# A change to a kernel

A Trainium2 kernel in raw Bass. Each change is traced through the code before it is run; then its result is given, and at the end why.

## The inputs

From the reference program:

~~~python
D_MODEL = 1024
BATCH = 1
SEQ = 512
DEPTH = 2
GRID_W = 64
CTX_LEN = 256
HEAD_DIM = 64
GROUP_W = D_MODEL // 4
A_HEADS = GROUP_W // HEAD_DIM
A_KV = A_HEADS // 2
B_HEADS = GROUP_W // HEAD_DIM
B_KV = B_HEADS // 2
F_CH = 64
F_GROUPS = GROUP_W // F_CH
R_HEADS = GROUP_W // HEAD_DIM
MIX_W = 4 * GROUP_W
Q_BLOCK = 128
WINDOW = 128
RET_CHUNK = 128
ROPE_THETA = 10000.0
FF_DIM = -(-8 * D_MODEL // (3 * 256)) * 256
ALPHA = (2.0 * DEPTH) ** 0.25
BETA = (8.0 * DEPTH) ** -0.25
NORM_EPS = 1e-6
NEG_INF = -1e30
F32 = jnp.float32
SPLITS = (A_HEADS * HEAD_DIM, A_KV * HEAD_DIM, A_KV * HEAD_DIM,
          B_HEADS * HEAD_DIM, B_KV * HEAD_DIM, B_KV * HEAD_DIM,
          F_GROUPS * F_CH,
          GROUP_W, GROUP_W, GROUP_W, GROUP_W)
SPLIT_IDX = tuple(int(i) for i in np.cumsum(SPLITS)[:-1])
IN_W = sum(SPLITS)
kernel_name = 'hybrid_parallel_group_dit_block'
_drawn_inputs = setup_inputs
def setup_inputs(seed: int = 0) -> dict:
    key = jax.random.key(seed)
    ks = jax.random.split(key, 20)
    D = D_MODEL
    def nrm(k, shape, s):
        return jax.random.normal(k, shape, F32) * s
    gamma0 = 1.0 - 2.0 ** (-5.0 - jnp.arange(R_HEADS, dtype=F32))
    decay_logit = jnp.log(gamma0 / (1.0 - gamma0))
    return {
        'x': nrm(ks[0], (BATCH, SEQ, D), 1.0),
        'c': nrm(ks[1], (BATCH, D), 1.0),
        'ctx': nrm(ks[2], (BATCH, CTX_LEN, D), 1.0),
        'c_ctx': nrm(ks[3], (D,), 1.0),
        'w_mod': nrm(ks[4], (DEPTH, D, 6 * D), 0.5 * D ** -0.5),
        'b_mod': nrm(ks[5], (DEPTH, 6 * D), 0.02),
        'w_in': nrm(ks[6], (DEPTH, D, IN_W), D ** -0.5),
        'a_q_norm': 1.0 + nrm(ks[7], (DEPTH, HEAD_DIM), 0.02),
        'a_k_norm': 1.0 + nrm(ks[8], (DEPTH, HEAD_DIM), 0.02),
        'b_sink': nrm(ks[9], (DEPTH, B_HEADS), 0.5),
        'f_mix': nrm(ks[10], (DEPTH, F_GROUPS, F_CH, F_CH), F_CH ** -0.5),
        'r_decay': decay_logit[None, None, :] + nrm(ks[11], (DEPTH, 2, R_HEADS), 0.05),
        'r_gn_w': 1.0 + nrm(ks[12], (DEPTH, GROUP_W), 0.02),
        'w_out': nrm(ks[13], (DEPTH, MIX_W, D), BETA * MIX_W ** -0.5),
        'ln1_w': 1.0 + nrm(ks[14], (DEPTH, D), 0.02),
        'ln1_b': nrm(ks[15], (DEPTH, D), 0.02),
        'w_gate_up': nrm(ks[16], (DEPTH, D, 2 * FF_DIM), D ** -0.5),
        'w_down': nrm(ks[17], (DEPTH, FF_DIM, D), BETA * FF_DIM ** -0.5),
        'ln2_w': 1.0 + nrm(ks[18], (DEPTH, D), 0.02),
        'ln2_b': nrm(ks[19], (DEPTH, D), 0.02),
    }
def setup_inputs(seed=0):
    import zlib
    import numpy as np
    out = dict(_drawn_inputs(seed))
    spreads = {}
    factors = {'ctx': 3.921,
     'c_ctx': 2.954,
     'b_mod': 5.306,
     'a_q_norm': 33.922,
     'a_k_norm': 29.09,
     'b_sink': 25.64,
     'r_gn_w': 51.831}
    for name, (base, spread) in spreads.items():
        noise = np.random.default_rng([zlib.crc32(name.encode()), seed]).standard_normal(out[name].shape)
        drawn = base * np.exp(spread * noise) if base else spread * noise
        out[name] = __import__('jax').numpy.asarray(drawn.astype(out[name].dtype))
    for name, factor in factors.items():
        out[name] = (out[name] * factor).astype(out[name].dtype)
    return out
~~~

## The kernel

This version passes the check below. Parts that the changes do not touch are left out, as marked.

~~~python
from contextlib import ExitStack
import numpy as np
import concourse.bass as bass
from concourse import mybir
ALU = mybir.AluOpType
ACT = mybir.ActivationFunctionType
F32 = mybir.dt.float32
R32 = mybir.dt.float32r
AX = mybir.AxisListType.X
P = 128
D = 1024
DEPTH = 2
CTX, SEQ = 256, 512
TOK = CTX + SEQ
NT = TOK // P
CT = CTX // P
HD = 64
FF = 2816
FC = FF // P
HALF = FC // 2
KC = D // P
GRID_W = 64
ALPHA = (2.0 * DEPTH) ** 0.25
# ... lines 24 to 28 left out
SEGMENTS = {"modA": [0] * 8, "win": [4] * 9, "modB": [0] * 8, "modG": [0] * 4, "wout": [4] * 4, "modC": [0] * 4,
            "gu0": [4] * HALF, "dn0": [4, 4, 3] * 2, "gu1": [4] * HALF, "dn1": [4, 4, 3] * 2}
MOD_BLOCKS = {"modA": [0, 1, 2, 3], "modB": [6, 7, 8, 9], "modG": [4, 5], "modC": [10, 11]}
# ... lines 32 to 41 stand in the diff
    for key in order:
        unit0[key], slot0[key], block0[key] = len(units), slots, blocks
        for n in SEGMENTS[key[1]]:
# ... lines 45 to 47 left out
            units.append((key, n, slots, mods, sent[len(units) % 2]))
        blocks += len(MOD_BLOCKS.get(key[1], ()))
    return order, unit0, slot0, block0, units
ORDER, UNIT0, SLOT0, BLOCK0, UNITS = plan()
def tables():
# ... lines 53 to 64 left out
    for name, a in (("rope_grid", grid), ("rope_seq", seq)):
        t[name] = a.reshape(SEQ // P, P, 2, HD).transpose(1, 0, 2, 3).astype(f)
# ... lines 67 to 69 left out
    a = 2 * np.pi * (np.outer(np.arange(HD), np.arange(HD)) % HD) / HD
    ch = np.zeros((P, 2, P))
    for g in range(2):
        s = slice(g * HD, g * HD + HD)
        ch[s, 0, s] = np.cos(a) / np.sqrt(HD)
        ch[s, 1, s] = -np.sin(a) / np.sqrt(HD)
# ... lines 76 to 82 left out
def build(nc, x, c, ctx_in, c_ctx, w_mod, b_mod, w_in, a_q_norm, a_k_norm, b_sink, f_mix, r_decay,
# ... lines 84 to 86 left out
    with stack:
        base = (nc.sbuf_base + 63) // 64 * 64
        at = [base]
# ... lines 90 to 98 left out
        stage = place("stage", [P, 2, 2048])
        ring_hi = place("ring_hi", [P, RING, 512], R32)
        ring_lo = place("ring_lo", [P, RING, 512], R32)
        PR = at[0]
        at[0] += 62720
        BR = at[0]
# ... lines 105 to 118 left out
        probs_T = place("probs_T", [P, 2, TOK], offset=BR + 9216)
        o_attn = place("o_attn", [P, 2, 256], offset=PR + 55296)
# ... lines 121 to 140 left out
        bc = place("bc", [P, 4, D], offset=BR)
# ... lines 142 to 145 left out
        mod_row = place("mod_row", [3, 2, 512])
        qk_w = place("qk_w", [P, 2, HD])
        st = place("st", [P, NT, 34])
        c_row = place("c_row", [2 * KC, P], offset=PR)
        c_silu = place("c_silu", [P, 2, KC])
        mod_col = place("mod_col", [P, 4, KC, 2])
# ... lines 152 to 167 left out
        sel = place("sel", [3, 2])
        assert at[0] <= nc.sbuf_usable_end, at[0]
        ps = stack.enter_context(nc.psum_tensor("ps", [P, 8, 512], F32))
        sems = {}
        def sem(*name):
            key = "_".join(str(n) for n in name)
            if key not in sems:
                sems[key] = stack.enter_context(nc.semaphore(key))
            return sems[key]
        x_in, c_in, const_in = sem("x_in"), sem("c_in"), sem("const_in")
        unit_in = [sem("unit_in", 0), sem("unit_in", 1)]
# ... lines 179 to 184 stand in the diff
            return ALL if l < DEPTH - 1 else LAT
        def block_tiles(l, b):
            return tiles_of(l) if b in (2, 4) else ALL
        def pre_count(l, b, n):
            return sum(len(block_tiles(l, a)) for a in range(b)) + n + 1
        def unit_wait(e, u):
            e.wait_ge(unit_in[u % 2], 16 * UNITS[u][4])
        def unit_release_wait(e, u):
            _, n, slots, mods, _ = UNITS[u]
            e.wait_ge(w_ready, slots) if n else e.wait_ge(mod_used, mods)
        MOD_KEYS = [(*key, i) for key in ORDER for i in range(len(MOD_BLOCKS.get(key[1], ())))]
        MOD_OUT = {}
        n_out = 0
        for key in ORDER:
            for i, _ in enumerate(MOD_BLOCKS.get(key[1], ())):
                k = 1 if key[1] in ("modA", "modB") else (2 if key[0] < DEPTH - 1 else 1)
                MOD_OUT[(*key, i)] = (n_out, k)
                n_out += k
        def mod_done(l, seg):
            n, k = MOD_OUT[(l, seg, len(MOD_BLOCKS[seg]) - 1)]
            return n + k
# ... lines 206 to 210 left out
        def win_last_slot(l, b):
            return SLOT0[(l, "win")] + (8 * b + 7 if b < 4 else 35)
        def dn_slot(l, p, j):
            return SLOT0[(l, f"dn{p // 2}")] + (p % 2) * HALF + j
        def hid_slot(p, j):
            if p < 2:
                s = (p * HALF + j) % 3
                return hs_hi[:, s, :], hs_lo[:, s, :]
            s = ((p - 2) * HALF + j) % 8
            return act_hi[:, s, :], act_lo[:, s, :]
        def hid_slot_wait(e, l, p, j):
            n, depth = (p % 2) * HALF + j, 3 if p < 2 else 8
            if n >= depth:
                m = n - depth
                e.wait_ge(ring_used, dn_slot(l, p - p % 2 + m // HALF, m % HALF) + 1)
            elif p >= 2:
                e.wait_ge(ring_used, SLOT0[(l, "dn1")])
# ... lines 228 to 239 left out
        def ret_items(l):
            items = []
            for h in range(4):
                items += [(h, s, True) for s in ALL]
# ... lines 244 to 249 stand in the diff
                if name == "scale_plus_1":
                    return 1
                if l[0] == "pre":
# ... lines 253 to 255 left out
            n_attn, n_ret, need_ctx = len(attn_items(l)), len(ret_items(l)), l < DEPTH - 1
            return {
                "win_acc": sum(blocks) - 5, "wout_acc": 2 * (nt - 1), "dn_acc": 4 * (nt - 1),
                "pre_ready": sum(blocks), "post_ready": sum(blocks[:4]), "qk_T": sum(blocks[:4]),
                "qk_read": sum(blocks[:4]), "ssq_ready": NT, "rms_sd": NT, "qkw_in": 32 if l == 0 else 64,
                "scores_ready": n_attn, "neg_ready": n_attn, "probs_ready": n_attn, "probs_T_done": n_attn,
                "probs_T_ready": n_attn, "probs_T2_ready": sum(len(i[3]) > 4 for i in attn_items(l)),
                "values_done": n_attn, "o_read": n_attn, "o_T": 2 * nt, "o_hi": 2 * nt, "o_T_lo": 2 * nt,
                "sink_in": 16, "lg_in": 16, "lg_exp": 1, "pad_zero": 1, "q_pad": n_attn, "k_pad": n_ret, "lg_ln": 1, "delta_in": 16,
# ... lines 265 to 269 left out
                "four_lo": 4 if need_ctx else 2, "norm_in": 64, "silu_ready": 2 * HALF, "hid_ready": 2 * HALF,
                "hid_hi": 4 * HALF, "hid_split": 4 * HALF, "wout_read": 2 * nt, "dn_read": 4 * nt,
            }[name]
        def need(e, name, l, n):
            before = NORMS[:NORMS.index(l)] if isinstance(l, tuple) else range(l)
            e.wait_ge(sem(name), n + sum(signals(name, k) for k in before))
        block = stack.enter_context(nc.Block())
        @block.sync
        def _(sp):
            def send(u, src):
                if u >= 2:
                    unit_release_wait(sp, u - 2)
                sp.dma_start(stage[:, u % 2, 0:src[1]].rearrange(src[2], **src[3]), src[0]).then_inc(unit_in[u % 2], 16)
# ... lines 283 to 287 left out
            for l, seg in ORDER:
                u0 = UNIT0[(l, seg)]
                if seg in MOD_BLOCKS:
                    for i, b in enumerate(MOD_BLOCKS[seg]):
                        m = BLOCK0[(l, seg)] + i
                        if m >= 2:
                            sp.wait_ge(mod_out, sum(MOD_OUT[MOD_KEYS[m - 2]]))
                        sp.dma_start(mod_row[2:3, m % 2, :], b_mod[l:l + 1, b * 512:(b + 1) * 512]).then_inc(bias_row_in[m % 2], 16)
# ... lines 296 to 305 left out
                elif seg[:2] == "gu":
# ... lines 307 to 318 left out
                    unit_release_wait(sp, u0 + HALF - 3)
                    send_gu(HALF - 1, f0 + HALF - 1)
                else:
                    f0 = HALF * int(seg[2])
# ... lines 323 to 325 left out
            for n, t in enumerate(LAT):
# ... lines 327 to 330 left out
        def _(pool):
            def split(g, par, j, n_hi):
                nc.gpsimd.tensor_scalar(ring_hi[:, g % RING, :], stage[:, par, j * 512:(j + 1) * 512], 1.0, 0.0,
                                        ALU.mult, ALU.add).then_inc(w_hi, 1)
                pool.wait_ge(w_hi, n_hi)
                nc.gpsimd.tensor_tensor(ring_lo[:, g % RING, :], stage[:, par, j * 512:(j + 1) * 512],
                                        ring_hi[:, g % RING, :].bitcast(F32), ALU.subtract).then_inc(w_ready, 1)
            def pads(l):
                items, rets = attn_items(l), ret_items(l)
                need(pool, "qk_read", l, sum(len(block_tiles(l, b)) for b in range(4)))
                for a in range(2):
                    other = slice((1 - a) * HD, (1 - a) * HD + HD)
# ... lines 343 to 345 left out
                for i, (g, t, h, _) in enumerate(items):
                    rows = slice((h // 2) * HD, (h // 2) * HD + HD)
# ... lines 348 to 352 left out
                for i, (h, s, _) in enumerate(rets):
                    rows = slice((h % 2) * HD, (h % 2) * HD + HD)
                    if i >= 2:
# ... lines 356 to 361 stand in the diff
                nc.gpsimd.tensor_tensor(act_lo[:, :, c], hbuf[:, n % 2, :].rearrange("p (k t) -> p k t", k=KC),
                                        act_hi[:, :, c].bitcast(F32), ALU.subtract).then_inc(sem("act_ready"), 1)
            norm_before = {(l, "win"): ("pre", 0) if l == 0 else (l - 1, 2) for l in range(DEPTH)}
# ... lines 365 to 371 stand in the diff
                lows = []
                if (l, seg) in norm_before:
                    key = norm_before[(l, seg)]
                    tiles = tiles_of(key[0]) if key[0] != "pre" else ALL
                    lows = [(key, n, t) for n, t in enumerate(tiles)]
                    while len(lows) > 3:
                        norm_low(*lows.pop(0))
                for n in SEGMENTS[seg]:
                    unit_wait(pool, u0)
# ... lines 381 to 389 left out
        def _(pe):
# ... lines 391 to 394 left out
            def mod_segment(l, seg):
                for i, b in enumerate(MOD_BLOCKS[seg]):
                    m = BLOCK0[(l, seg)] + i
                    if m >= 2:
                        pe.wait_ge(mod_row_ready, m - 1)
                    for h in range(2):
                        u = UNIT0[(l, seg)] + 2 * i + h
                        unit_wait(pe, u)
                        for k in range(4):
                            mm = nc.tensor.matmul(ps[0:2, m % 2, :], c_silu[:, :, 4 * h + k],
                                                  stage[:, u % 2, k * 512:(k + 1) * 512],
                                                  start=(4 * h + k == 0), stop=(4 * h + k == 7))
                        mm.then_inc(mod_used, 1)
                    pe.wait_ge(mod_row_ready, m + 1)
                    pe.wait_ge(bias_row_in[m % 2], 16 * (m // 2 + 1))
                    n, k = MOD_OUT[(l, seg, i)]
                    for o in range(k):
                        if n + o >= 2:
                            pe.wait_ge(mod_out_read, n + o - 1)
                        bank = 2 + (n + o) % 2
                        if seg in ("modA", "modB"):
                            for q in range(4):
                                mm = nc.tensor.matmul(ps[:, bank, 2 * q:2 * q + 2], mod_row[:, m % 2, q * P:(q + 1) * P],
                                                      sel[:, 0:2], start=True, stop=True)
                        else:
# ... lines 420 to 425 stand in the diff
                    need(pe, "h_ready", key, n)
                for k in range(KC):
                    mm = nc.tensor.transpose(ps[:, 6 + k // 4, (k % 4) * P:(k % 4 + 1) * P], xn[:, n % 2, k * P:(k + 1) * P],
                                             ident[:, :])
                mm.then_inc(sem("xn_T"), 1)
            def project(l):
                g = SLOT0[(l, "win")]
# ... lines 433 to 444 left out
                for b in range(5):
                    tiles = block_tiles(l, b)
                    width, ks, slots = (512, 1, 8) if b < 4 else (256, 2, 4)
                    for j in range(slots):
                        pe.wait_ge(w_ready, g + 1)
                        for n, t in enumerate(tiles):
# ... lines 451 to 476 left out
            def attention(l):
# ... lines 478 to 480 left out
                def scores(i):
# ... lines 482 to 485 left out
                    bank = 2 * (i % 2)
# ... lines 487 to 489 left out
                    for k in keys:
                        if runs and runs[-1][1] + runs[-1][2] == k and (col // 512 == runs[-1][0] // 512):
                            runs[-1][2] += 1
                        else:
                            runs.append([col, k, 1])
                        col += P
                    flat = ps[:, bank:bank + 2, :].rearrange("p b n -> p (b n)")
                    for r, (c0, k0, m) in enumerate(runs):
# ... lines 498 to 501 left out
                        for a, (kk, which) in enumerate(masks):
                            o = c0 + (kk - k0) * P
                            mm = nc.tensor.matmul(flat[:, o:o + P], ident[:, :], mask[:, which, :],
                                                  start=False, stop=(a == len(masks) - 1), skip_group_check=True)
                    mm.then_inc(sem("scores_ready"), 1)
                def transpose_probs(i):
                    _, _, _, keys = items[i]
                    need(pe, "probs_ready", l, i + 1)
                    if i >= 1:
                        need(pe, "probs_T_ready", l, i)
                        n = sum(len(items[a][3]) > 4 for a in range(i))
# ... lines 513 to 518 left out
                def values(i):
                    g, t, h, keys = items[i]
                    need(pe, "probs_T_ready", l, i + 1)
# ... lines 522 to 551 stand in the diff
                need_ctx = l < DEPTH - 1
                n_t = len(tiles_of(l))
                def scores(i):
                    h, s, lat = items[i]
                    cols = slice(CTX, TOK) if lat else slice(0, CTX)
                    need(pe, "k_pad", l, i + 1)
# ... lines 558 to 563 left out
                    mm.then_inc(sem("ret_scores"), 1)
                def values(i):
                    h, s, lat = items[i]
                    need(pe, "decayed_ready", l, i + 1)
                    first = i % per == 0
                    if first and h >= 2:
                        need(pe, "o_ret_ready", l, h - 1)
                    queries = range(4) if lat else range(2)
                    for a in queries:
                        col = (a if lat else 4 + a) * HD
                        mm = nc.tensor.matmul(ps[:, 2 + h % 2, col:col + HD], decayed[:, i % 2, a * P:(a + 1) * P],
# ... lines 575 to 590 stand in the diff
                                              start=True, stop=True)
                mm.then_inc(sem("g_done"), 1)
                need(pe, "g_ready", l, 1)
                for n, t in enumerate(tiles):
# ... lines 595 to 621 left out
                for n, t in enumerate(tiles):
# ... lines 623 to 628 left out
            def mix_out(l):
# ... lines 630 to 635 left out
                pe.wait_ge(mod_out_read, mod_done(l, "modG"))
# ... lines 637 to 647 left out
                last_pass(l, key, tiles, "wout", 1, g, 8, lambda j, s: (act_hi[:, j, s], act_lo[:, j, s]), None)
# ... lines 649 to 671 left out
            def gate_up(l, fh):
# ... lines 673 to 676 left out
                def chunk(g, f, i, slot_base, hid_base, first_pair):
                    bank = 4 * (f % 2)
# ... lines 679 to 703 left out
            def down(l, fh):
                tiles = tiles_of(l)
                nt = len(tiles)
                for dh in range(2):
                    p = 2 * fh + dh
                    n_outer = 3 if p == 3 else HALF
                    for j in range(n_outer):
                        g = dn_slot(l, p, j)
                        pe.wait_ge(w_ready, g + 1)
                        need(pe, "hid_split", l, p * HALF + j + 1)
                        a_hi, a_lo = hid_slot(p, j)
                        for n, t in enumerate(tiles):
                            if j == 0:
                                if dh == 0:
                                    need(pe, "hid_ready", l, (fh + 1) * HALF)
# ... lines 719 to 721 left out
                            mm = product(ps[:, t, :], a_hi[:, s], a_lo[:, s], ring_hi[:, g % RING, :],
                                         ring_lo[:, g % RING, :], j == 0, j == HALF - 1)
                            if n == nt - 1:
                                mm.then_inc(ring_used, 1)
                            elif j == HALF - 1:
                                mm.then_inc(sem("dn_acc"), 1)
                    if p == 3:
                        last_pass(l, (l, 2), tiles, "dn", 3, dn_slot(l, 3, 3), 11,
                                  lambda j, s: tuple(h[:, s] for h in hid_slot(3, 3 + j)),
                                  lambda j: need(pe, "hid_split", l, 3 * HALF + 3 + j + 1))
            pe.wait_ge(const_in, 16 * N_CONST)
            pe.wait_ge(sem("c_row_ready"), 1)
            nc.tensor.transpose(ps[:, 0, 0:2 * KC], c_row[:, :], ident[0:2 * KC, 0:2 * KC]).then_inc(sem("c_T"), 1)
            pe.wait_ge(c_ready, 1)
            mod_segment(0, "modA")
            for n in range(NT):
                transposes(("pre", 0), n)
            for l in range(DEPTH):
# ... lines 740 to 754 stand in the diff
                mod_segment(l, "modC")
# ... lines 756 to 765 stand in the diff
            a = nc.scalar
            def mod_segment(l, seg):
                for i, b in enumerate(MOD_BLOCKS[seg]):
                    m = BLOCK0[(l, seg)] + i
                    n, k = MOD_OUT[(l, seg, i)]
                    if m >= 2:
                        act.wait_ge(mod_out, sum(MOD_OUT[MOD_KEYS[m - 2]]))
                    act.wait_ge(mod_used, 2 * (m + 1))
                    a.activation(mod_row[0:2, m % 2, :], ps[0:2, m % 2, :], ACT.Copy).then_inc(mod_row_ready, 1)
                    for o in range(k):
                        act.wait_ge(mod_out, n + o + 1)
                        bank = 2 + (n + o) % 2
                        if seg in ("modA", "modB"):
                            which = b // 2 if seg == "modA" else b // 2 - 1
                            dst = mod_col[:, which, 4 * (b % 2):4 * (b % 2) + 4, :]
# ... lines 781 to 786 stand in the diff
                which = 0 if key[1] != 1 else 1
                if not last:
                    need(act, "scale_plus_1", key, 1)
                for step in range(nt + 5):
                    for s in (5, 4, 3, 2, 1):
# ... lines 792 to 808 left out
                        elif s == 4 and not last:
# ... lines 810 to 812 left out
                            for k in range(KC):
                                ins = a.activation(hbuf[:, n % 2, k * P:(k + 1) * P], ps[:, 6 + k // 4, (k % 4) * P:(k % 4 + 1) * P],
                                                   ACT.Identity, bias=mod_col[:, 2 * which, k, stream:stream + 1],
                                                   scale=mod_col[:, 2 * which + 1, k, stream:stream + 1])
                            ins.then_inc(sem("h_ready"), 1)
                        elif s == 5 and not last:
                            need(act, "h_ready", key, n + 1)
                            a.activation(act_hi[:, :, t * P:(t + 1) * P], hbuf[:, n % 2, :].rearrange("p (k t) -> p k t", k=KC),
                                         ACT.Copy).then_inc(sem("h_hi"), 1)
            def project(l):
# ... lines 823 to 836 left out
                for b in range(5):
                    if 0 < b < 4:
                        if b == 1:
                            for n, t in enumerate(ALL):
                                need(act, "ssq_ready", l, n + 1)
                                a.activation(rms[:, t, :], ssq[:, t, :], ACT.Sqrt, bias=eps[:, :], scale=1.0 / HD).then_inc(sem("rms_sd"), 1)
# ... lines 843 to 845 left out
                    for n, t in enumerate(tiles):
# ... lines 847 to 858 left out
                        elif b == 3:
                            a.activation(v_ret[:, t, :], acc[:, 256:512], ACT.Copy)
                            ins = a.activation(pre[:, t, 0:256], acc[:, 0:256], ACT.Copy)
# ... lines 862 to 864 left out
                for n, t in enumerate(block_tiles(l, 3)):
                    read_T(3, n, t)
            def attention(l):
# ... lines 868 to 880 left out
                def read_T2(i):
# ... lines 882 to 888 left out
                    a.activation(probs_T[:, i % 2, 512:512 + n], ps[:, 5, 0:n], ACT.Copy).then_inc(sem("probs_T2_ready"), 1)
                def out_hi(q):
                    g, t, _, _ = items[4 * q]
                    need(act, "o_T", l, q + 1)
# ... lines 893 to 898 stand in the diff
                    if 2 <= s < total + 2:
# ... lines 900 to 905 stand in the diff
                need_ctx = l < DEPTH - 1
                need(act, "lg_in", l, 16)
                a.activation(lg_raw[:, :], lg_raw[:, :], ACT.Exp, scale=-1.0).then_inc(sem("lg_exp"), 1)
# ... lines 909 to 920 left out
                def head_out(h):
                    need(act, "ret_values", l, per * (h + 1))
                    src = ps[:, 2 + h % 2, :].rearrange("p (t v) -> p t v", v=HD)
                    if need_ctx:
                        a.activation(o_ret[:, 0:CT, h * HD:(h + 1) * HD], src[:, 4:6, :], ACT.Copy, scale=0.125)
# ... lines 926 to 933 stand in the diff
                need_ctx = l < DEPTH - 1
                tiles = tiles_of(l)
# ... lines 936 to 940 left out
                for g in range(4):
                    r = slice((g % 2) * HD, (g % 2) * HD + HD)
# ... lines 943 to 945 left out
                a.activation(g_mat[:, :, :], ps[:, 4, :].rearrange("p (c n) -> p c n", c=2), ACT.Copy).then_inc(sem("g_ready"), 1)
# ... lines 947 to 952 left out
                for n, t in enumerate(tiles):
                    need(act, "ab_done", l, n + 1)
                    a.activation(four_ab[:, t, :], ps[:, 4 + (n + 1) % 2, :], ACT.Copy).then_inc(sem("ab_ready"), 1)
                for ch in range(2):
                    need(act, "four_done", l, ch + 1)
                    a.activation(act_hi[:, 4 + ch, CTX:TOK], ps[:, 6 + ch, :], ACT.Copy).then_inc(sem("four_hi"), 1)
                if need_ctx:
                    for ch in range(2):
                        need(act, "four_done", l, 2 + ch + 1)
                        a.activation(act_hi[:, 4 + ch, 0:CTX], ps[:, ch, 0:CTX], ACT.Copy).then_inc(sem("four_hi"), 1)
                for n, t in enumerate(tiles):
                    need(act, "y_T", l, n + 1)
                    a.activation(act_hi[:, 6:8, t * P:(t + 1) * P], ps[:, 4 + n % 2, 0:256].rearrange("p (k t) -> p k t", t=P),
                                 ACT.Copy).then_inc(sem("y_hi"), 1)
                    if n + 2 < len(tiles):
                        group_sd(n + 2)
            def load_norm(l, w, b):
                act.dma_start(bc[:, 2, :], w[l].partition_broadcast(P)).then_inc(sem("norm_in"), 16)
                act.dma_start(bc[:, 3, :], b[l].partition_broadcast(P)).then_inc(sem("norm_in"), 16)
            def gate_half(l, fh):
# ... lines 973 to 975 left out
                def chunk(e, done, free):
                    act.wait_ge(ring_used, done)
# ... lines 978 to 984 left out
                with act.Fori(1, HALF // 2) as i:
                    for e in range(2):
                        chunk(e, i * 8 + (g0 + 4 * e + 4), i * 2 + (fh * HALF + e - 1))
                chunk(0, g0 + 4 * HALF, fh * HALF + HALF - 2)
            def down_hi(l, fh):
                cols = slice(0 if l < DEPTH - 1 else CTX, TOK)
                need(act, "hid_ready", l, (fh + 1) * HALF)
                for p in (2 * fh, 2 * fh + 1):
                    for j in range(HALF):
                        hid_slot_wait(act, l, p, j)
                        a.activation(hid_slot(p, j)[0][:, cols], hid[:, j, cols], ACT.Copy).then_inc(sem("hid_hi"), 1)
            act.dma_start(c_row[0:KC, :], c[0].rearrange("(k p) -> k p", p=P)).then_inc(c_in, 16)
            act.dma_start(c_row[KC:2 * KC, :], c_ctx.rearrange("(k p) -> k p", p=P)).then_inc(c_in, 16)
            act.dma_start(sel[:, :], tab["sel"]).then_inc(const_in, 16)
# ... lines 999 to 1007 left out
            a.activation(c_silu[:, :, :], ps[:, 0, 0:2 * KC].rearrange("p (s k) -> p s k", s=2), ACT.Copy).then_inc(c_ready, 1)
            mod_segment(0, "modA")
# ... lines 1010 to 1012 left out
            for l in range(DEPTH):
# ... lines 1014 to 1018 left out
                    act.dma_start(rope_grid[:, :, :, :], tab["rope_grid"]).then_inc(sem("qkw_in"), 16)
                    act.dma_start(rope_seq[:, :, :, :], tab["rope_seq"]).then_inc(sem("qkw_in"), 16)
# ... lines 1021 to 1027 stand in the diff
                need(act, "values_done", l, len(attn_items(l)))
                need(act, "o_T", l, 2 * nt)
                act.dma_start(delta[:, :], tab["delta"]).then_inc(sem("delta_in"), 16)
                act.dma_start(dft_lat[:, :, :, :], tab["dft_lat"]).then_inc(sem("four_in"), 16)
                retention(l)
# ... lines 1033 to 1047 stand in the diff
        def _(dve):
            v = nc.vector
            step_no = [0]
# ... lines 1051 to 1055 left out
            def done(ins, name):
                raised[name] = raised.get(name, 0) + 1
                ins.then_inc(sem(name), 1)
                dve.wait_ge(sem(name), raised[name])
            def low(dst, src, high):
                return v.tensor_tensor(dst, src, high.bitcast(F32), ALU.subtract)
            def residual(l, seg, p, n, t, nt, last_slot, half, fresh):
                acc_wait(dve, l, seg, p, n, nt, last_slot)
                y = ps[:, t, :]
                cols = slice(half * 512, half * 512 + 512)
                link(v.tensor_tensor(y, y, bc[:, 0 if t >= CT else 1, cols], ALU.mult))
                if fresh:
                    ins = v.scalar_tensor_tensor(X[:, t, cols], X[:, t, cols], ALPHA, y, ALU.mult, ALU.add)
                else:
                    ins = v.tensor_tensor(X[:, t, cols], X[:, t, cols], y, ALU.add)
                done(ins, seg + "_read")
            def half_stats(t, o, h):
                return v.bn_stats(st[:, t, o + 6 * h:o + 6 * h + 6], X[:, t, h * 512:(h + 1) * 512])
            def variance(t, o, signal):
                done(v.bn_aggr(st[:, t, o + 12:o + 14], st[:, t, o:o + 12]), signal)
            def norm_steps(key, tiles, first):
                last = key == (DEPTH - 1, 2)
                which = 0 if key[1] != 1 else 1
                if not last:
                    seg = "modB" if which else "modA"
                    lay = 0 if key[0] == "pre" else (key[0] if which else key[0] + 1)
                    dve.wait_ge(mod_out_read, mod_done(lay, seg))
                    done(v.tensor_scalar_add(mod_col[:, 2 * which + 1, :, :], mod_col[:, 2 * which + 1, :, :], 1.0), "scale_plus_1")
                for step in range(len(tiles) + 2):
                    for s in (2, 1, 0):
# ... lines 1086 to 1093 left out
                        elif s == 1:
                            if first:
# ... lines 1096 to 1101 left out
                                ins = v.scalar_tensor_tensor(X[:, t, :], X[:, t, :], st[:, t, 15:16], bc[:, 3, :],
# ... lines 1103 to 1115 left out
            def project(l):
# ... lines 1117 to 1121 left out
                def rotate(dst, src, heads, grid, t):
# ... lines 1123 to 1131 left out
                    for s in range(2):
                        ins = v.tensor_tensor(t5[:, :, :, s, :], s5[:, :, :, 1 - s, :],
# ... lines 1134 to 1140 left out
                def arrange(b, n, t):
# ... lines 1142 to 1146 left out
                    if b == 0:
# ... lines 1148 to 1155 left out
                        ins = v.tensor_tensor(dst[:, 256:384].rearrange("p (h d) -> p h d", d=HD),
# ... lines 1157 to 1178 left out
                for b in range(4):
                    tiles = block_tiles(l, b)
                    if b == 0:
                        for n, t in enumerate(tiles):
                            need(dve, "pre_ready", l, n + 1)
                            link(v.tensor_tensor(tmp2[:, 0:384], pre[:, t, 0:384], pre[:, t, 0:384], ALU.mult))
                            done(v.reduce_sum(ssq[:, t, :], tmp2[:, 0:384].rearrange("p (h d) -> p h d", d=HD), AX), "ssq_ready")
                    for n, t in enumerate(tiles):
                        need(dve, "pre_ready", l, pre_count(l, b, n))
                        arrange(b, n, t)
            def attention(l):
                items = attn_items(l)
                total = len(items)
                def maxima(i):
# ... lines 1193 to 1201 left out
                    done(ins, "neg_ready")
                def read_T(i):
# ... lines 1204 to 1208 left out
                    done(v.tensor_copy(probs_T[:, i % 2, 0:n], ps[:, 4, 0:n]), "probs_T_ready")
                def output(i):
# ... lines 1211 to 1213 left out
                    if g == "B":
                        link(v.tensor_tensor(expsum[:, m], expsum[:, m], expsink[:, m], ALU.add))
                    link(v.reciprocal(rden[:, m], expsum[:, m]))
# ... lines 1217 to 1223 stand in the diff
                    need(dve, "o_hi", l, q + 1)
                    ch = 0 if g == "A" else 2
                    c = slice(t * P, (t + 1) * P)
                    done(low(act_lo[:, ch:ch + 2, c], ps[:, 7, 256:512].rearrange("p (k t) -> p k t", t=P),
                        act_hi[:, ch:ch + 2, c]), "o_T_lo")
# ... lines 1229 to 1240 left out
            def retention(l):
                items = ret_items(l)
                per = len(items) // 4
                def strip_arg(h):
                    link(v.tensor_scalar_mul(strip[:, h % 2, :], delta[:, 0:896], lg[:, 0, h:h + 1]))
                    done(v.scalar_tensor_tensor(strip[:, h % 2, :], delta[:, 0:896], lg[:, 1, h:h + 1], strip[:, h % 2, :],
                                           ALU.mult, ALU.min), "strip_arg")
                def strip_end(h):
                    need(dve, "strip_exp", l, 3 * (h + 1))
                    v.tensor_tensor(strip[:, h % 2, 384:512], strip[:, h % 2, 384:512], ident[:, :], ALU.add)
                    done(v.tensor_tensor(strip_ctx[:, h % 2, :], strip_ctx[:, h % 2, :], ctx_part[:, :], ALU.add), "strip_ready")
# ... lines 1252 to 1357 left out
            for l in range(DEPTH):
# ... lines 1359 to 1364 left out
                dve.wait_ge(mod_out_read, mod_done(l, "modG"))
# ... lines 1366 to 1377 left out
                dve.wait_ge(mod_out_read, mod_done(l, "modC"))
# ... lines 1379 to 1385 left out
def kernel(**inputs):
# ... lines 1387 to 1392 left out
    for name in _INS:
        a = _np.ascontiguousarray(inputs[name])
        arrays[f"in_{name}_dram"] = a
        args.append(nc.dram_tensor(f"in_{name}_dram", a.shape, _mybir.dt.from_np(a.dtype), kind="ExternalInput").ap())
    for i, (shape, dtype) in enumerate(_OUTS):
        dt = _mybir.dt.from_np(_np.dtype(dtype))
        args.append(nc.dram_tensor(f"out_{i}_dram", shape, dt, kind="ExternalOutput").ap())
# ... lines 1400 to 1403 left out
~~~

## The check

Each version is built for the chip and then run in the instruction-level simulator with its race detector on. The run must end, and the outputs must be finite and agree with the reference within bounds. A version can fail by a data race, a semaphore race, a deadlock, NaN or inf, wrong values, a read of memory that it has not written, or a refusal by the build. The simulator fills memory that was never written with NaN and refuses most reads of bytes that still belong to an earlier tile.

## Change 1, to the kernel above

~~~diff
--- before.py
+++ after.py
@@ -32,10 +32,10 @@
 def plan():
     order = [(0, "modA")]
     for l in range(DEPTH):
-        order += [(l, s) for s in ("win", "modB", "modG", "wout", "gu0", "modC", "dn0", "gu1")]
+        order += [(l, "win"), (l, "modB")]
         if l + 1 < DEPTH:
             order.append((l + 1, "modA"))
-        order.append((l, "dn1"))
+        order += [(l, s) for s in ("modG", "wout", "gu0", "modC", "dn0", "gu1", "dn1")]
     unit0, slot0, block0, units = {}, {}, {}, []
     slots = mods = blocks = 0
     sent = [0, 0]
@@ -179,6 +179,7 @@
         bias_row_in = [sem("bias_row_in", 0), sem("bias_row_in", 1)]
         w_hi, w_ready, ring_used, mod_used = sem("w_hi"), sem("w_ready"), sem("ring_used"), sem("mod_used")
         mod_row_ready, mod_out, mod_out_read = sem("mod_row_ready"), sem("mod_out"), sem("mod_out_read")
+        mod_half_done, mod_half_ready = sem("mod_half_done"), sem("mod_half_ready")
         c_ready = sem("c_ready")
         N_CONST = 5
         def tiles_of(l):
@@ -244,6 +245,11 @@
                 if l < DEPTH - 1:
                     items += [(h, s, False) for s in range(CT)]
             return items
+        def attn_fill(l):
+            return [(l, "modB", i) for i in range(4)] + [(l + 1, "modA", i) for i in range(2 if l + 1 < DEPTH else 0)]
+        def ret_fill(l):
+            return [(l + 1, "modA", i) for i in range(2, 4 if l + 1 < DEPTH else 2)] + [(l, "modG", i) for i in range(2)]
+        FILL_NO = {item: n for n, item in enumerate(i for l in range(DEPTH) for i in attn_fill(l) + ret_fill(l))}
         NORMS = [("pre", 0)] + [(l, w) for l in range(DEPTH) for w in (1, 2)]
         def signals(name, l):
             if isinstance(l, tuple):
@@ -356,6 +362,7 @@
                         need(pool, "ret_scores", l, i - 1)
                     nc.gpsimd.tensor_scalar(padded[rows, 2 * (h % 2) + i % 2, :], k_ret[rows, h // 2, s * P:(s + 1) * P],
                                             1.0, 0.0, ALU.mult, ALU.add).then_inc(sem("k_pad"), 1)
+                need(pool, "k_pad", l, len(rets))
             def norm_low(key, n, t):
                 c = slice(t * P, (t + 1) * P)
                 need(pool, "h_hi", key, n + 1)
@@ -365,7 +372,7 @@
             norm_before.update({(l, "gu0"): (l, 1) for l in range(DEPTH)})
             for l, seg in ORDER:
                 u0, g0 = UNIT0[(l, seg)], SLOT0[(l, seg)]
-                if seg == "modB":
+                if seg == "wout":
                     pads(l)
                 if seg in MOD_BLOCKS:
                     continue
@@ -420,6 +427,42 @@
                             mm = nc.tensor.matmul(ps[:, bank, :], sel[:, o:o + 1].to_broadcast([3, P]), mod_row[:, m % 2, :],
                                                   start=True, stop=True)
                         mm.then_inc(mod_out, 1)
+            def mod_quarter(item, q, bank):
+                l, seg, i = item
+                m = BLOCK0[(l, seg)] + i
+                if q == 0:
+                    pe.wait_ge(mod_row_ready, m)
+                for k in range(KC):
+                    u = UNIT0[(l, seg)] + 2 * i + k // 4
+                    if q == 0 and k % 4 == 0:
+                        unit_wait(pe, u)
+                    c = (k % 4) * 512 + q * P
+                    mm = nc.tensor.matmul(ps[0:2, bank, (q % 2) * P:(q % 2 + 1) * P], c_silu[:, :, k],
+                                          stage[:, u % 2, c:c + P], start=(k == 0), stop=(k == KC - 1))
+                    if q == 3 and k % 4 == 3:
+                        mm.then_inc(mod_used, 1)
+                if q == 1:
+                    mm.then_inc(mod_half_done, 1)
+            def mod_columns(item, bank):
+                l, seg, i = item
+                m = BLOCK0[(l, seg)] + i
+                pe.wait_ge(mod_half_ready, FILL_NO[item] + 1)
+                pe.wait_ge(mod_row_ready, m + 1)
+                pe.wait_ge(bias_row_in[m % 2], 16 * (m // 2 + 1))
+                pe.wait_ge(mod_out_read, MOD_OUT[item][0])
+                for q in range(4):
+                    mm = nc.tensor.matmul(ps[:, bank, P + 2 * q:P + 2 * q + 2], mod_row[:, m % 2, q * P:(q + 1) * P], sel[:, 0:2],
+                                          start=True, stop=True)
+                mm.then_inc(mod_out, 1)
+            def mod_gates(l):
+                for i in range(len(MOD_BLOCKS["modG"])):
+                    m = BLOCK0[(l, "modG")] + i
+                    n, k = MOD_OUT[(l, "modG", i)]
+                    pe.wait_ge(bias_row_in[m % 2], 16 * (m // 2 + 1))
+                    for o in range(k):
+                        pe.wait_ge(mod_out_read, n + o - 1)
+                        nc.tensor.matmul(ps[:, 2 + (n + o) % 2, :], sel[:, o:o + 1].to_broadcast([3, P]), mod_row[:, m % 2, :],
+                                         start=True, stop=True).then_inc(mod_out, 1)
             def transposes(key, n):
                 need(pe, "xn_ready", key, n + 1)
                 if n > 0:
@@ -522,30 +565,48 @@
                     n = sum(len(items[a][3]) > 4 for a in range(i + 1))
                     if n:
                         need(pe, "probs_T2_ready", l, n)
-                    if i >= 2:
-                        need(pe, "o_read", l, i - 1)
+                    if i >= 1:
+                        need(pe, "o_read", l, i)
                     for a, k in enumerate(keys):
-                        mm = nc.tensor.matmul(ps[:, 6 + i % 2, 0:HD], probs_T[:, i % 2, a * P:(a + 1) * P],
+                        mm = nc.tensor.matmul(ps[:, 6, 0:HD], probs_T[:, i % 2, a * P:(a + 1) * P],
                                               v_attn[g][:, k, (h // 2) * HD:(h // 2 + 1) * HD],
                                               start=(a == 0), stop=(a == len(keys) - 1))
                     mm.then_inc(sem("values_done"), 1)
                 def out_T(q):
                     need(pe, "o_read", l, 4 * q + 4)
+                    s = 4 * q + 7
+                    i, half = divmod(s, 8)
+                    if i < len(fill):
+                        pe.wait_ge(mod_half_ready, FILL_NO[fill[i]] + 1)
+                        if half == 7:
+                            pe.wait_ge(mod_row_ready, BLOCK0[fill[i][:2]] + fill[i][2] + 1)
+                    if 0 < i <= len(fill):
+                        pe.wait_ge(mod_out_read, MOD_OUT[fill[i - 1]][0] + 1)
                     for k in range(2):
                         mm = nc.tensor.transpose(ps[:, 7, 256 + k * P:256 + (k + 1) * P], o_attn[:, q % 2, k * P:(k + 1) * P], ident[:, :])
                     mm.then_inc(sem("o_T"), 1)
+                fill = attn_fill(l)
                 for s in range(total + 5):
                     if s < total:
                         scores(s)
                     if 2 <= s < total + 2:
                         transpose_probs(s - 2)
                     if 3 <= s < total + 3:
-                        i = s - 3
-                        if i % 2 and i >= 5:
-                            need(pe, "o_T_lo", l, (i - 1) // 4)
-                        values(i)
+                        values(s - 3)
                     if s >= 4 and (s - 4) % 4 == 3 and s - 4 < total:
                         out_T((s - 4) // 4)
+                    i, q = divmod(s, 8)
+                    if q % 2 == 0 and i < len(fill):
+                        if s > 4:
+                            need(pe, "o_T_lo", l, (s - 3) // 4)
+                        if q == 2 and i > 0:
+                            pe.wait_ge(mod_out_read, MOD_OUT[fill[i]][0])
+                        if q == 4:
+                            pe.wait_ge(mod_half_ready, FILL_NO[fill[i]] + 1)
+                        mod_quarter(fill[i], q // 2, 7)
+                    if q == 1 and 0 < i <= len(fill):
+                        need(pe, "o_T_lo", l, (s - 3) // 4)
+                        mod_columns(fill[i - 1], 7)
             def retention(l):
                 items = ret_items(l)
                 per = len(items) // 4
@@ -575,16 +636,27 @@
                                               v_ret[:, s, h * HD:(h + 1) * HD], start=(first and a == 0),
                                               stop=(i % per == per - 1 and a == queries[-1]), skip_group_check=True)
                     mm.then_inc(sem("ret_values"), 1)
+                fill = ret_fill(l)
                 for s in range(len(items) + 2):
                     if s < len(items):
                         scores(s)
                     if s >= 2:
                         values(s - 2)
+                    i, q = divmod(s, 8)
+                    if q % 2 == 0 and i < len(fill):
+                        if q == 0 and i > 0:
+                            pe.wait_ge(mod_half_ready, FILL_NO[fill[i]])
+                        mod_quarter(fill[i], q // 2, 4 + q // 4)
+                    if q == 0 and 0 < i <= len(fill) and fill[i - 1][1] != "modG":
+                        mod_columns(fill[i - 1], 6)
             def fourier(l):
                 need_ctx = l < DEPTH - 1
                 tiles = tiles_of(l)
                 need(pe, "four_in", l, 16 * (7 if need_ctx else 6))
                 need(pe, "o_T_lo", l, len(tiles) * 2)
+                pe.wait_ge(mod_row_ready, BLOCK0[(l, "modG")] + 2)
+                pe.wait_ge(mod_half_ready, FILL_NO[(l, "modG", 1)] + 1)
+                pe.wait_ge(mod_out_read, MOD_OUT[(l, "modG", 0)][0])
                 for ch in range(2):
                     for w in range(2):
                         mm = nc.tensor.matmul(ps[:, 4, ch * 256 + w * P:ch * 256 + (w + 1) * P], chan[:, w, :], mix_bd[:, ch, :],
@@ -740,15 +812,13 @@
                 tiles = tiles_of(l)
                 project(l)
                 need(pe, "pre_ready", l, pre_count(l, 4, len(tiles) - 1))
-                mod_segment(l, "modB")
-                pe.wait_ge(mod_out_read, mod_done(l, "modB"))
                 need(pe, "qk_read", l, sum(len(block_tiles(l, b)) for b in range(4)))
                 attention(l)
                 retention(l)
                 fourier(l)
                 need(pe, "four_lo", l, 4 if l < DEPTH - 1 else 2)
                 need(pe, "o_ret_ready", l, 4)
-                mod_segment(l, "modG")
+                mod_gates(l)
                 mix_out(l)
                 gate_up(l, 0)
                 need(pe, "hid_ready", l, HALF)
@@ -756,10 +826,6 @@
                 pe.wait_ge(mod_out_read, mod_done(l, "modC"))
                 down(l, 0)
                 gate_up(l, 1)
-                if l < DEPTH - 1:
-                    need(pe, "hid_ready", l, 2 * HALF)
-                    mod_segment(l + 1, "modA")
-                    pe.wait_ge(mod_out_read, mod_done(l + 1, "modA"))
                 down(l, 1)
         @block.scalar
         def _(act):
@@ -781,6 +847,30 @@
                             a.activation(dst, ps[:, bank, 0:8].rearrange("p (k s) -> p k s", s=2), ACT.Copy).then_inc(mod_out_read, 1)
                         else:
                             a.activation(bc[:, o, (b % 2) * 512:(b % 2 + 1) * 512], ps[:, bank, :], ACT.Copy).then_inc(mod_out_read, 1)
+            def mod_rows(item, half, bank):
+                l, seg, i = item
+                m = BLOCK0[(l, seg)] + i
+                if half == 0:
+                    act.wait_ge(mod_out, sum(MOD_OUT[MOD_KEYS[m - 2]]))
+                    act.wait_ge(mod_half_done, FILL_NO[item] + 1)
+                else:
+                    act.wait_ge(mod_used, 2 * (m + 1))
+                a.activation(mod_row[0:2, m % 2, half * 256:half * 256 + 256], ps[0:2, bank, 0:256],
+                             ACT.Copy).then_inc(mod_row_ready if half else mod_half_ready, 1)
+            def mod_columns(item, bank):
+                l, seg, i = item
+                act.wait_ge(mod_out, MOD_OUT[item][0] + 1)
+                b = MOD_BLOCKS[seg][i]
+                which = b // 2 if seg == "modA" else b // 2 - 1
+                a.activation(mod_col[:, which, 4 * (b % 2):4 * (b % 2) + 4, :],
+                             ps[:, bank, P:P + 8].rearrange("p (k s) -> p k s", s=2), ACT.Copy).then_inc(mod_out_read, 1)
+            def mod_gates(l):
+                for i, b in enumerate(MOD_BLOCKS["modG"]):
+                    n, k = MOD_OUT[(l, "modG", i)]
+                    for o in range(k):
+                        act.wait_ge(mod_out, n + o + 1)
+                        a.activation(bc[:, o, (b % 2) * 512:(b % 2 + 1) * 512], ps[:, 2 + (n + o) % 2, :],
+                                     ACT.Copy).then_inc(mod_out_read, 1)
             def norm_steps(key, tiles):
                 last = key == (DEPTH - 1, 2)
                 nt = len(tiles)
@@ -893,6 +983,7 @@
                     ch = 0 if g == "A" else 2
                     a.activation(act_hi[:, ch:ch + 2, t * P:(t + 1) * P], ps[:, 7, 256:512].rearrange("p (k t) -> p k t", t=P),
                                  ACT.Copy).then_inc(sem("o_hi"), 1)
+                fill = attn_fill(l)
                 for s in range(total + 5):
                     if s < total:
                         probabilities(s)
@@ -900,6 +991,11 @@
                         read_T2(s - 2)
                     if s >= 4 and (s - 4) % 4 == 3 and s - 4 < total:
                         out_hi((s - 4) // 4)
+                    i, q = divmod(s, 8)
+                    if q in (2, 6) and i < len(fill):
+                        mod_rows(fill[i], q // 4, 7)
+                    if q == 1 and 0 < i <= len(fill):
+                        mod_columns(fill[i - 1], 7)
             def retention(l):
                 items = ret_items(l)
                 per = len(items) // 4
@@ -926,8 +1022,14 @@
                     a.activation(o_ret[:, CT:NT, h * HD:(h + 1) * HD], src[:, 0:4, :], ACT.Copy, scale=0.125).then_inc(sem("o_ret_ready"), 1)
                 strips(0)
                 strips(1)
+                fill = ret_fill(l)
                 for h in range(4):
+                    if h < len(fill):
+                        mod_rows(fill[h], 0, 4)
+                        mod_rows(fill[h], 1, 5)
                     head_out(h)
+                    if h < len(fill) and fill[h][1] != "modG":
+                        mod_columns(fill[h], 6)
                     if h + 2 < 4:
                         strips(h + 2)
             def fourier(l):
@@ -1021,7 +1123,6 @@
                 act.dma_start(sink[:, :], b_sink[l].partition_broadcast(P)).then_inc(sem("sink_in"), 16)
                 act.dma_start(lg_raw[:, :], r_decay[l].rearrange("a b -> (a b)").partition_broadcast(P)).then_inc(sem("lg_in"), 16)
                 project(l)
-                mod_segment(l, "modB")
                 need(act, "sink_in", l, 16)
                 need(act, "post_ready", l, pre_count(l, 3, NT - 1))
                 attention(l)
@@ -1033,15 +1134,13 @@
                 fourier(l)
                 need(act, "four_done", l, 4 if l < DEPTH - 1 else 2)
                 load_norm(l, ln1_w, ln1_b)
-                mod_segment(l, "modG")
+                mod_gates(l)
                 norm_steps((l, 1), tiles)
                 load_norm(l, ln2_w, ln2_b)
                 gate_half(l, 0)
                 mod_segment(l, "modC")
                 down_hi(l, 0)
                 gate_half(l, 1)
-                if l < DEPTH - 1:
-                    mod_segment(l + 1, "modA")
                 down_hi(l, 1)
                 norm_steps((l, 2), tiles)
         @block.vector
@@ -1217,7 +1316,7 @@
                     need(dve, "values_done", l, i + 1)
                     if q >= 2 and h == 0:
                         need(dve, "o_T", l, q - 1)
-                    done(v.tensor_scalar_mul(o_attn[:, q % 2, h * HD:(h + 1) * HD], ps[:, 6 + i % 2, 0:HD],
+                    done(v.tensor_scalar_mul(o_attn[:, q % 2, h * HD:(h + 1) * HD], ps[:, 6, 0:HD],
                                         rden[:, m]), "o_read")
                 def out_low(q):
                     g, t, _, _ = items[4 * q]
~~~

### Trace

1. Hunks in order.
 - `plan`: order per layer becomes win, modB, next layer's modA, modG, wout, gu0, modC, dn0, gu1, dn1.
 - New semaphores `mod_half_done` and `mod_half_ready`; `attn_fill`, `ret_fill` and `FILL_NO`.
 - Pool: a wait on `k_pad` at the end of `pads`, called now at "wout".
 - PE: `mod_quarter`, `mod_columns`, `mod_gates`. Attention values use bank 6 only; fills use bank 7, columns 0:256. Retention fills use banks 4, 5, 6. `fourier` gets three waits. The modB, modG and next-modA segments leave PE and ACT.
 - ACT: `mod_rows`, `mod_columns`, `mod_gates`. DVE: `output` reads bank 6.

2. Block numbers. Layer 0: modA 0-3, modB 4-7, layer 1's modA 8-11, modG 12-13, modC 14-15. Layer 1: modB 16-19, modG 20-21, modC 22-23. `MOD_OUT` starts: modB 4-7, modA 8-11, modG (12,2),(14,2), modC (16,2),(18,2), modB of layer 1 20-23. Fills run modB, modA 0-1, then modA 2-3, modG, which is the block order, so `mod_used`, `mod_row_ready` and `mod_out` advance in plan order. `FILL_NO` is 0-9, then 10-15.

3. Do the loops hold every fill? `o_T` signals 2*nt and one `out_T` serves four items, so total is 48 and 32. Layer 0 has 6 fills of 8 steps, layer 1 has 4: exactly 48 and 32. The last columns fall at s=49 and s=33, inside `range(total + 5)`. Retention has 32 and 24 items, against 4 and 2 fills; columns fall at s=8 and 16 in layer 0, none in layer 1. All fit.

4. Bank 7, item 0. s=0 and s=2 write columns 0:128 and 128:256; the second raises `mod_half_done`. ACT at step 2 waits for it and reads 0:256. `out_T` comes at 4q+7, so next is s=7. At s=4 PE waits `mod_half_ready` 1 before overwriting 0:128. s=6 writes the last quarter and raises `mod_used` twice (k=3, k=7); ACT waits `2 * (m + 1)` and reads. `out_T(0)` at s=7 waits `mod_row_ready` m+1. PE never writes while ACT reads these rows.

5. Middle, s=8 to 15. s=8 waits `o_T_lo` (8-3)//4=1, so ACT's and DVE's reads of `out_T(0)` are over. s=9 waits 6//4=1, then writes 128:136. s=10 waits `mod_out_read` up to the previous item's columns. s=11, `out_T(1)`, waits `mod_half_ready` and `mod_out_read`. s=12 waits `o_T_lo` 2. s=15 waits `mod_row_ready`. Last: s=49 waits 46//4=11, and `out_T(11)` at s=51 has i=6 and waits for `fill[5]`'s columns to be read. Layer 1: s=33 waits 30//4=7 before `out_T(7)` at s=35. No PE write meets a read in the bank.

6. `start=True` in shared bank 7: does a columns matmul break a sum? The Trainium skill's PSUM page says such a matmul clears the bank's written bits, not data. Each quarter runs its eight accumulating matmuls within one call, so no sum is open across s=9 or `out_T`. The values group in bank 6 is likewise issued whole.

7. The single values bank. `values(i)` waits `o_read` i, so DVE has read item i-1. Could that hang? `out_T(q)` already required `o_read` 4q+4 at step 4q+7, so DVE's output(i) is reachable by step i+4. `values(i)` at step i+3 needs output(i-1), and comes after scores and transposes of that step. DVE's loop (lines 1229 to 1240) is left out, but that older wait fixes its lag for every fourth item. The old wait at s=8 also required `o_T_lo` 1 before `values(5)`; the new one is after it. No cycle appears.

8. ACT against PE. ACT at step 2 needs PE through step 2, which needs `probs_ready` 1, from ACT step 0. At step 6 PE needs read_T and read_T2 of item 3 and output(2); ACT's part is step 5. Steps 9 and 10 go PE columns, ACT read, PE quarter. This order is acyclic.

9. SP. The bias of block m waits `sum(MOD_OUT[MOD_KEYS[m - 2]])`. Block 6 waits 5, raised at s=9, and is first needed at s=16. Block 12 waits 11, raised at retention s=8, needed at s=16. Block 13 waits 12, raised at s=16, needed at s=24. Both of a block's units stay in the two stage halves until its fourth quarter raises `mod_used`. Sends are in lines 296 to 305, left out; a bias prefetched a block further cannot be judged.

10. `mod_row`. ACT rewrites slot m%2 only after the `mod_out` of m-2, and PE columns wait both ACT halves and `16 * (m // 2 + 1)`. modG rows 12 and 13 remain until `mod_gates`; block 14 waits 14, so both gate matmuls of block 12 are over.

11. Retention. Bank 4 takes quarters 0 and 1, bank 5 quarters 2 and 3. `fill[1]` at s=8 waits `mod_half_ready` for `fill[0]`, and `mod_row_ready` m protects bank 5. Earlier readers of banks 4 and 5 closed with `probs_T_ready` and `probs_T2_ready`, of bank 6 with `o_read`. Scores' bank is in lines 558 to 563, left out.

12. ACT retention order. Layer 0: `head_out(0)` needs s=9, its columns s=8; strips(2) follow, needed by values(16) at s=18. `head_out(1)` needs s=17, columns s=16, and strips(3) precede s=26. Layer 1: rows of `fill[1]` need s=14, `head_out(1)` needs s=13, while `o_ret_ready` 2 is first needed at s=20. No hang.

13. `fourier` waits `mod_row_ready` 14, `mod_half_ready`, and `mod_out_read` 12, so banks 4, 5 and 6 are free; `o_T_lo` frees 7. `mod_gates` alternates banks 2 and 3 after `o_ret_ready` 4; out 14 waits `mod_out_read` 13, the read of out 12. ACT writes `bc` where the old modG did.

14. `mod_col`. Layer 1's modA now lands in entries 0 and 1 during layer 0. Their earlier reader, norm ("pre", 0), is earlier on ACT, after `scale_plus_1`. DVE adds 1 for (0, 2) only after `mod_done(1, "modA")`=12. Norm (0, 1) waits 8 and uses entries 2 and 3. Values stay right.

15. Removed blocks. Before attention PE still waits `pre_ready` for all five blocks and `qk_read`, which ends ACT's project. Before `down(l, 1)` the `hid_ready` wait also stands inside `down`. Pool skips the mod segments, so `pads` keeps its queue place; its added `k_pad` wait equals its own increments.

16. The riskiest access is PE's bank 7 traffic against ACT and DVE reads; `need(pe, "o_T_lo", l, (s - 3) // 4)` with the `mod_half_ready`, `mod_row_ready` and `mod_out_read` waits closes it. No fault is found in the printed lines; what remains rests on the unprinted scores bank and SP sends. The forecast is a pass.

Verdict before the run: it passes the check (chance of passing: 82 in 100).

### Result

The version passed the check.

## Why change 1 passed

A near version failed with a data race:

~~~text
RaceCondition: Serialization hazard (Pool instruction with Q7 core 0 reading SBUF partitions 64-79 then Pool instruction with Q7 core 4 reading SBUF partitions 64-79): the earlier instruction is Pool instruction #165 and engine Pool is only synchronized with Pool instructions through #164 when the current instruction issues; two Q7 cores both reading, or both writing, the same 16 SBUF partitions at the same time can corrupt data and hang the Pool engine (seen on trn2 hardware). Make the Pool engine wait for the earlier instruction's completion before it issues the current one.
Earlier instruction:
[cut]
~~~

From that version to this one:

~~~diff
--- before.py
+++ after.py
@@ -363,4 +363,5 @@
                     nc.gpsimd.tensor_scalar(padded[rows, 2 * (h % 2) + i % 2, :], k_ret[rows, h // 2, s * P:(s + 1) * P],
                                             1.0, 0.0, ALU.mult, ALU.add).then_inc(sem("k_pad"), 1)
+                need(pool, "k_pad", l, len(rets))
             def norm_low(key, n, t):
                 c = slice(t * P, (t + 1) * P)
~~~

The place most likely to break is the end of `pads`. Its last loop copies `k_ret[rows, h // 2, s * P:(s + 1) * P]` with `rows = slice((h % 2) * HD, (h % 2) * HD + HD)`; the last items have h=3, so rows 64 to 127. Pool counts its Q7 cores from the operand's start partition, so core 0 reads partitions 64-79 there. The change calls `pads` at "wout" instead of "modB". What Pool runs next is, as before, the wout work, whose `split` operands start at partition 0, so core 4 reads 64-79.

The added `need(pool, "k_pad", l, len(rets))` makes Pool wait for the last copy's completion before it issues that work. The near version lacks only this line, and its message names such a pair: core 0, then core 4, both reading 64-79, the earlier instruction #165 unsynchronised. That #165 is the last `k_pad` copy is likely; the message is cut.

The rule, that two Q7 cores must not both read the same 16 partitions at once, comes from the message. The Trainium skill's GPSIMD page supports it only in part: consecutive Pool instructions are no barrier between cores.

On a chip. No chip run of this version is shown, and a pass in the simulator leaves that open.

The trace in hindsight. The forecast was right, but the risk the near version met was not weighed. Step 15 saw the wait and dismissed it: "its added `k_pad` wait equals its own increments". That count is true, 24 for layer 1 and 24+32 counted over both, but it misses what the wait orders. Step 16's "riskiest access" is PE's bank 7 traffic; the near run points to Pool.

Step 15's "so `pads` keeps its queue place" holds: "modB", "modG" and layer 1's "modA" are skipped, so wout's work followed `pads` before too. What protected the old kernel there is likely later-arriving units: its `mod_segment(l, "modG")` came after `retention(l)`, and `unit_release_wait(sp, u - 2)` held the first wout unit for that segment's `mod_used`, which the change raises inside retention, before its last `scores`. This was not run apart.

Steps 9 and 11 rested on left-out sends and scores lines; step 7 on the left-out DVE loop. The pass settles these for the simulator.

To carry over. When a change moves Pool work, or lets the data that neighbouring Pool work waits for arrive earlier, compare start partitions of neighbouring operands: if different Q7 cores would touch the same 16 partitions, look for a wait on the earlier instruction's completion between them.
